# A change to a kernel

A Trainium2 kernel in Tile. Each change is traced through the code before it is run; then its result is given, and at the end why.

## The inputs

From the reference program:

~~~python
D_MODEL = 2048
BATCH = 1
SEQ = 512
DEPTH = 1
HEAD_DIM = 64
ATT_WIDTH = 1024
RWKV_WIDTH = 1024
MIX_WIDTH = ATT_WIDTH + RWKV_WIDTH
N_ATT_HEADS = ATT_WIDTH // HEAD_DIM
N_RWKV_HEADS = RWKV_WIDTH // HEAD_DIM
DIL_PATTERNS = ((128, 1), (512, 4), (2048, 16))
ATT_BLOCK = 128
ROPE_THETA = 10000.0
DECAY_LORA = 64
AAA_LORA = 64
GATE_LORA = 160
NORM_EPS = 1e-5
LNX_EPS = 64e-5
SHIFT_WIDTH = 3 * RWKV_WIDTH + DECAY_LORA + AAA_LORA + GATE_LORA
IN_WIDTH = 4 * ATT_WIDTH + SHIFT_WIDTH + RWKV_WIDTH
kernel_name = 'hymba_rwkv7_dilated_attention_hybrid'
_first_inputs = setup_inputs
_narrow_inputs = setup_inputs
~~~

The reference program's inputs, by name, type and shape:

~~~text
x: float32 [1, 512, 2048]
norm_g: float32 [1, 2048]
w_in: float32 [1, 2048, 8480]
shift_mu: float32 [1, 3360]
w0: float32 [1, 1024]
w2: float32 [1, 64, 1024]
a0: float32 [1, 1024]
a2: float32 [1, 64, 1024]
g2: float32 [1, 160, 1024]
k_k: float32 [1, 1024]
k_a: float32 [1, 1024]
r_k: float32 [1, 16, 64]
lnx_g: float32 [1, 1024]
lnx_b: float32 [1, 1024]
w_out: float32 [1, 2048, 2048]
final_g: float32 [2048]
~~~

## The kernel

This version passes the check below.

~~~python
import math
from contextlib import ExitStack
import numpy as np
import concourse.bass as bass
import concourse.tile as tile
from concourse import mybir
from concourse.masks import make_identity
from concourse._compat import with_exitstack
F32 = mybir.dt.float32
F32R = mybir.dt.float32r
I32 = mybir.dt.int32
AF = mybir.ActivationFunctionType
ALU = mybir.AluOpType
AX = mybir.AxisListType
PSUM = bass.MemoryType.PSUM
DRAM = bass.MemoryType.DRAM
P = 128
T = 512
D = 2048
KT = D // P
NP = 8
C = 64
NCH = T // C
KAPPA = math.exp(-0.5)
EPS = 1e-5
LNX_EPS = 64e-5
VB = 352
PV = {}
_o = 0
for _n, _c in (("mu", 25), ("mu_gl", 2), ("w0", 8), ("a0", 8), ("k_k", 8), ("k_a", 8),
               ("r_k", 8), ("lnx_g", 8), ("lnx_b", 8), ("norm_g", 16)):
    PV[_n] = _o
    _o += _c
NPV = _o
@with_exitstack
def hymba_kernel(ctx: ExitStack, tc: tile.TileContext, xT, x, wa, wb, wo, pv, w2a2, g2, fg,
                 cst, rope, amask, bmask, out):
    nc = tc.nc
    ctx.enter_context(tc.manual_schedule())
    V, S, G, TE = nc.vector, nc.scalar, nc.gpsimd, nc.tensor
    hp = ctx.enter_context(tc.tile_pool(name="hp", bufs=1))
    cp = ctx.enter_context(tc.tile_pool(name="cp", bufs=1))
    wp = ctx.enter_context(tc.tile_pool(name="wp", bufs=3))
    kp = ctx.enter_context(tc.tile_pool(name="kp", bufs=1))
    sp = ctx.enter_context(tc.tile_pool(name="sp", bufs=4))
    pm = ctx.enter_context(tc.tile_pool(name="pm", bufs=4, space=PSUM))
    pp = ctx.enter_context(tc.tile_pool(name="pp", bufs=4, space=PSUM))
    dp = ctx.enter_context(tc.tile_pool(name="dp", bufs=1, space=DRAM))
    K2N, K4N, RAWN, AHEAD = 22, 7, 2, 2
    def k2(shape, name, dt=F32):
        return kp.tile(shape, dt, tag="k2", bufs=K2N, name=name)
    def k4(shape, name, dt=F32):
        return kp.tile(shape, dt, tag="k4", bufs=K4N, name=name)
    def ps(name, shape=(P, 512)):
        return pp.tile(list(shape), F32, tag="ps", name=name)
    def small(shape, name, bufs=12, dt=F32):
        return sp.tile(shape, dt, tag=f"s{shape[1]}", bufs=bufs, name=name)
    pvt = cp.tile([P, NPV], F32, name="pvt")
    nc.scalar.dma_start(pvt, pv)
    def col(n, i):
        return pvt[:, PV[n] + i:PV[n] + i + 1]
    csts = cp.tile([P, 386], F32, name="csts")
    nc.scalar.dma_start(csts, cst)
    ident = csts[:, 0:128]
    maskmq = csts[:, 128:256]
    bones = csts[:, 256:384]
    hb2 = csts[:, 384:386]
    bmt = cp.tile([P, T], F32, name="bmt")
    nc.scalar.dma_start(bmt, bmask)
    dm = cp.tile([P, 256], F32, name="dm")
    nc.scalar.dma_start(dm, amask[:, 1280:1536])
    ones = cp.tile([P, P], F32, name="ones")
    V.memset(ones, 1.0)
    hw0 = cp.tile([P, 16], F32, name="hw0")
    V.tensor_scalar(hw0, pvt[:, PV["w0"]:PV["w0"] + 16], 0.5, None, ALU.mult)
    hth, htl = [], []
    rstd = cp.tile([P, T], F32, name="rstd")
    rtok = cp.tile([P, 4], F32, name="rtok")
    kt_b, xt_b = [], []
    def prologue():
        acc = k2([P, T], "acc")
        feed.load()
        for k in range(KT):
            xk = k2([P, T], f"xk{k}")
            nc.sync.dma_start(xk, xT[k])
            if k == 7:
                feed.load()
            hh = hp.tile([P, T], F32R, tag=f"hh{k}", name=f"hh{k}")
            hl = hp.tile([P, T], F32R, tag=f"hl{k}", name=f"hl{k}")
            S.activation(hh, xk, AF.Copy, scale=col("norm_g", k))
            V.scalar_tensor_tensor(hl, xk, col("norm_g", k), hh.bitcast(F32), ALU.mult, ALU.subtract)
            if k == 0:
                G.tensor_tensor(acc, xk, xk, ALU.mult)
                feed.split(0)
                feed.split(1)
            else:
                sq = k2([P, T], f"xsq{k}")
                S.activation(sq, xk, AF.Square)
                G.tensor_tensor(acc, acc, sq, ALU.add)
            if k == 7:
                feed.split(0)
                feed.split(1)
                feed.load()
                feed.load()
            hth.append(hh)
            htl.append(hl)
        start(rms(acc), 8.0)
        for i in range(2):
            kts = []
            for h in range(2):
                kt = cp.tile([P, NCH, C], F32, name=f"kt{i}{h}")
                G.tensor_copy(kt[H[h]], ident[H[h], H[h]][:, None, :].to_broadcast([64, NCH, C]))
                kts.append(kt)
            kt_b.append(kts)
            xt = cp.tile([P, NCH, C], F32, name=f"xtf{i}")
            G.memset(xt, 0.0)
            xt_b.append(xt)
    def rms(acc):
        pr = ps("pr")
        TE.matmul(pr, ones, acc, start=True, stop=True)
        V.tensor_scalar(rstd, pr, 1.0 / D, EPS, ALU.mult, ALU.add)
        prt = ps("prt")
        for t in range(4):
            TE.matmul(prt[:, t:t + 1], acc[:, t * P:(t + 1) * P], ones[:, 0:1], start=True, stop=True)
        V.tensor_scalar(rtok, prt[:, 0:4], 1.0 / D, EPS, ALU.mult, ALU.add)
        S.activation(rstd, rstd, AF.Sqrt)
        S.activation(rtok, rtok, AF.Sqrt)
        V.reciprocal(rstd, rstd)
        V.reciprocal(rtok, rtok)
        yield 0.9, 0.0
    chunks = []
    class Feeder:
        def __init__(self):
            self.loaded = self.split_done = self.taken = 0
            self.raw, self.hl = {}, {}
        def load(self):
            i = self.loaded
            if i >= len(chunks):
                return
            self.loaded += 1
            src, shape, name = chunks[i]
            n = shape[1] * shape[2]
            raw = wp.tile([P, 1024], F32, tag="raw", bufs=RAWN, name=f"raw{i}_{name}")
            nc.sync.dma_start(raw[:, :n].rearrange("p (a b) -> p a b", b=shape[2]), src)
            self.raw[i] = raw
        def split(self, part, nparts=2):
            i = self.split_done
            if i >= len(chunks) or i not in self.raw:
                return
            src, shape, name = chunks[i]
            n = shape[1] * shape[2]
            if part == 0:
                self.hl[i] = (wp.tile([P, 1024], F32R, tag="whi", name=f"whi{i}"),
                              wp.tile([P, 1024], F32R, tag="wlo", name=f"wlo{i}"))
            hi, lo = self.hl[i]
            sl = slice(part * n // nparts, (part + 1) * n // nparts)
            raw = self.raw[i]
            S.activation(hi[:, sl], raw[:, sl], AF.Copy)
            V.tensor_tensor(lo[:, sl], raw[:, sl], hi[:, sl].bitcast(F32), ALU.subtract)
            if part == nparts - 1:
                self.split_done += 1
                del self.raw[i]
        def get(self):
            i = self.taken
            self.taken += 1
            src, shape, name = chunks[i]
            n = shape[1] * shape[2]
            hi, lo = self.hl.pop(i)
            return (hi[:, :n].rearrange("p (a b) -> p a b", b=shape[2]),
                    lo[:, :n].rearrange("p (a b) -> p a b", b=shape[2]))
        def tick(self, j):
            if self.split_done < self.taken + AHEAD:
                if j in (1, 3):
                    self.split(j // 2)
            if j == 4 and self.loaded < self.split_done + RAWN:
                self.load()
    feed = Feeder()
    sides = []
    deferred = []
    def spend(us):
        for s_ in sides:
            s_[1] -= us
    def pump(us):
        spend(us)
        for s_ in list(sides):
            while s_[1] <= 0:
                try:
                    cost, wait = next(s_[0])
                except StopIteration:
                    sides.remove(s_)
                    break
                s_[1] = 0
                spend(cost)
                s_[1] = wait
    def start(gen, wait=0.0):
        sides.append([gen, wait])
    def after(n, fn):
        deferred.append([n, fn])
    def step(us):
        for d_ in list(deferred):
            d_[0] -= 1
            if d_[0] <= 0:
                deferred.remove(d_)
                d_[1]()
        pump(us)
    items = []
    def add_a(nt, name, fn):
        for kc in range(2):
            chunks.append((wa[nt, :, kc * 8:kc * 8 + 8, :], (P, 8, P), name))
        items.append(("a", name, fn))
    def add_v(b, fn):
        for kc in range(8):
            chunks.append((wb[b, :, kc * 2:kc * 2 + 2, :], (P, 2, VB), f"v{b}"))
        items.append(("v", b, fn))
    def add_o(nb, fn):
        for kc in range(8):
            chunks.append((wo[nb, :, kc * 2:kc * 2 + 2, :], (P, 2, 512), f"o{nb}"))
        items.append(("o", nb, fn))
    def add_call(fn):
        items.append(("c", None, fn))
    def run_main():
        for kind, name, fn in items:
            if kind == "c":
                fn()
            elif kind == "a":
                acc_ps = pm.tile([P, T], F32, tag="mm", name=f"mm_{name}")
                for kc in range(2):
                    hi, lo = feed.get()
                    for kk in range(8):
                        k = kc * 8 + kk
                        TE.matmul(acc_ps, hi[:, kk, :], hth[k], start=(k == 0), stop=False)
                        step(0.216)
                        TE.matmul(acc_ps, hi[:, kk, :], htl[k], start=False, stop=False)
                        step(0.216)
                        TE.matmul(acc_ps, lo[:, kk, :], hth[k], start=False, stop=(k == KT - 1))
                        feed.tick(kk)
                        step(0.216)
                after(2, lambda f=fn, a=acc_ps: f(a))
            else:
                n = VB if kind == "v" else 512
                pool, tag = (pp, "ps") if kind == "o" and name % 2 else (pm, "mm")
                acc_ps = [pool.tile([P, 512], F32, tag=tag, name=f"m{kind}{name}{t}") for t in range(4)]
                hs_, ls_ = (hth, htl) if kind == "v" else (mh, ml)
                for kc in range(8):
                    hi, lo = feed.get()
                    for kk in range(2):
                        k = kc * 2 + kk
                        for t in range(4):
                            o = acc_ps[t][:, 0:n]
                            tsl = slice(t * P, (t + 1) * P)
                            us = 0.216 * n / 512
                            TE.matmul(o, hs_[k][:, tsl], hi[:, kk, :], start=(k == 0), stop=False)
                            step(us)
                            TE.matmul(o, hs_[k][:, tsl], lo[:, kk, :], start=False, stop=False)
                            step(us)
                            TE.matmul(o, ls_[k][:, tsl], hi[:, kk, :], start=False, stop=(k == KT - 1))
                            feed.tick(kk * 4 + t)
                            step(us)
                after(2, lambda f=fn, a=acc_ps: f(a))
    def drain():
        while sides or deferred:
            step(1.0)
    def shift_evac(src, mu, name, rows=P, scaled=True):
        u = k2([P, T + 1], f"u_{name}")
        G.memset(u[:rows, 0:1], 0.0)
        if scaled:
            V.tensor_tensor(u[:rows, 1:T + 1], src, rstd[:rows], ALU.mult)
        else:
            S.copy(u[:rows, 1:T + 1], src)
        d = k2([P, T], f"d_{name}")
        G.tensor_tensor(d[:rows], u[:rows, 0:T], u[:rows, 1:T + 1], ALU.subtract)
        V.scalar_tensor_tensor(d[:rows], d[:rows], mu, u[:rows, 1:T + 1], ALU.mult, ALU.add)
        return d
    def flip_t(o, i, idn, row):
        if row == 0:
            TE.transpose(o, i, idn)
        else:
            TE.matmul(o, i, idn, start=True, stop=True)
    spill = {}
    def spill_out(key, t):
        d = dp.tile([P, T], F32, name=f"sp_{key}")
        nc.sync.dma_start(d, t)
        spill[key] = d
    H = [slice(0, 64), slice(64, 128)]
    state = {}
    scanned = set()
    def c3(t):
        return t.rearrange("p (c t) -> p c t", t=C)
    def pre(p, r, k, v):
        kt, xt = kt_b[p % 2], xt_b[p % 2]
        pc = slice(p * P, (p + 1) * P)
        wsl = cp.tile([P, P], F32, tag="w2a2s", bufs=2, name=f"w2a2_{p}")
        nc.sync.dma_start(wsl, w2a2[:, pc])
        kk = k2([P, T], f"kk{p}")
        S.activation(kk, k, AF.Copy, scale=col("k_k", p))
        sq = k2([P, T], f"sq{p}")
        S.activation(sq, kk, AF.Square)
        yield 0.0, 2.0
        pw = ps(f"pw{p}")
        TE.matmul(pw, wsl[0:64], tl[0:64], start=True, stop=True)
        sw = k2([P, T], f"sw{p}")
        S.activation(sw, pw, AF.Tanh, bias=hw0[:, p:p + 1], scale=0.5)
        V.tensor_scalar(sw, sw, 0.5, 0.5, ALU.mult, ALU.add)
        yield 0.86, 0.6
        pa = ps(f"pa{p}")
        TE.matmul(pa, wsl[64:128], tl[64:128], start=True, stop=True)
        a = k2([P, T], f"a{p}")
        S.activation(a, pa, AF.Tanh, bias=hw0[:, 8 + p:9 + p], scale=0.5)
        cum = k2([P, T], f"cum{p}")
        V.tensor_tensor_scan(cum, bmt, sw, 0.0, ALU.mult, ALU.add)
        V.tensor_scalar(a, a, 0.5, 0.5, ALU.mult, ALU.add)
        yield 0.86, 0.6
        pss = ps(f"pss{p}")
        TE.matmul(pss[0:2], hb2, sq, start=True, stop=True)
        W = k2([P, NCH, C + 1], f"W{p}")
        G.memset(W[:, :, 0:1], 1.0)
        S.activation(W[:, :, 1:C + 1], c3(cum), AF.Exp, scale=-KAPPA)
        wi = k2([P, NCH, C], f"wi{p}")
        S.activation(wi, c3(cum), AF.Exp, scale=KAPPA)
        sss = k2([2, T], f"sss{p}")
        S.copy(sss, pss[0:2])
        yield 0.86, 0.6
        ssd = dp.tile([2, T], F32, name=f"ssd{p}")
        nc.sync.dma_start(ssd, sss)
        ssb = sp.tile([P, 32], F32, tag="ssb", bufs=2, name=f"ssb{p}")
        for g in range(4):
            nc.sync.dma_start(ssb[32 * g:32 * g + 32, :], ssd.rearrange("h (b t) -> (h b) t", t=32))
        bt = k2([P, T], f"bt{p}")
        V.tensor_tensor(bt, kk, a, ALU.mult)
        while p >= 2 and p - 2 not in scanned:
            yield 0.0, 0.6
        wc = small([P, NCH], f"wc{p}")
        V.tensor_copy(wc[:, :, None], W[:, :, C:C + 1])
        F = [k4([P, NCH, P], f"F{h}_{p}") for h in range(2)]
        for h in range(2):
            G.tensor_tensor(F[h][H[h], :, C:P], c3(r)[H[h]], W[H[h], :, 1:C + 1], ALU.mult)
        for h in range(2):
            V.scalar_tensor_tensor(F[h][H[h], :, 0:C], c3(kk)[H[h]], -1.0, W[H[h], :, 0:C], ALU.mult, ALU.mult)
        V.tensor_tensor(c3(bt), c3(bt), wi, ALU.mult)
        yield 0.0, 1.3
        V.tensor_scalar(a, a, -1.0, col("k_a", p), ALU.add, ALU.mult)
        V.scalar_tensor_tensor(k, a, 1.0, k, ALU.add, ALU.mult)
        ktl = k2([P, T], f"ktl{p}")
        V.tensor_tensor(c3(ktl), c3(k), wi, ALU.mult)
        V.scalar_tensor_tensor(r, r, col("r_k", p), k, ALU.mult, ALU.mult)
        yield 0.0, 2.5
        mq = k4([P, NCH, P], f"mq{p}")
        mb = maskmq[:, None, :].to_broadcast([P, 4, P])
        for q in range(2):
            g1 = ps(f"g1_{p}{q}", (P, 4, P))
            for c4 in range(4):
                c = 4 * q + c4
                for h in range(2):
                    TE.matmul(g1[H[h], c4, :], bt[H[h], c * C:(c + 1) * C], F[h][H[h], c, :], start=True, stop=True)
            V.tensor_tensor(mq[:, 4 * q:4 * q + 4, :], g1, mb, ALU.mult)
            yield 1.0, 0.65
        md = dp.tile([2, NCH, 2, 32, 32], F32, name=f"md{p}")
        for h in range(2):
            for b in range(2):
                r0 = 64 * h + 32 * b
                nc.sync.dma_start(md[h, :, b].rearrange("c s t -> s c t"), mq[r0:r0 + 32, :, 32 * b:32 * b + 32])
        Mp = k4([P, 32, 32], f"Mp{p}")
        for g in range(4):
            nc.sync.dma_start(Mp[32 * g:32 * g + 32], md.rearrange("h c b s t -> (h c b) s t"))
        start(subst(p, Mp, ssb, xt), 6.0)
        for q in range(2):
            g2_ = ps(f"g2_{p}{q}", (P, 4, P))
            for c4 in range(4):
                c = 4 * q + c4
                for h in range(2):
                    TE.matmul(g2_[H[1 - h], c4, :], ktl[H[h], c * C:(c + 1) * C], F[h][H[h], c, :], start=True, stop=True)
            for h in range(2):
                V.tensor_tensor(F[h][H[1 - h], 4 * q:4 * q + 4, :], g2_[H[1 - h]], mb[H[1 - h]], ALU.mult)
            yield 1.0, 0.65
        A = [k2([P, NCH, C], f"A{h}_{p}") for h in range(2)]
        btok = k2([P, NCH, C], f"btok{p}")
        def tok(src, flip, name):
            t_ps = ps(name, (P, NCH, C))
            for c in range(NCH):
                for h in range(2):
                    ho = H[1 - h] if flip else H[h]
                    flip_t(t_ps[ho, c, :], src[H[h], c * C:(c + 1) * C], ident[H[h], H[h]], ho.start)
            return t_ps
        t_ps = tok(bt, False, f"tb{p}")
        S.copy(btok, t_ps)
        yield 0.8, 0.65
        t_ps = tok(ktl, True, f"tk{p}")
        for h in range(2):
            S.copy(kt[h][H[1 - h]], t_ps[H[1 - h]])
        yield 0.8, 0.65
        t_ps = tok(v, True, f"tv{p}")
        for h in range(2):
            S.copy(A[h][H[1 - h]], t_ps[H[1 - h]])
            G.memset(A[h][H[h], 0, :], 0.0)
        yield 0.8, 0.65
        pb = ps(f"pb{p}")
        TE.matmul(pb, bones, r, start=True, stop=True)
        bn = k2([P, T], f"bn{p}")
        V.tensor_tensor(bn, pb, v, ALU.mult)
        state[p] = dict(F=F, mq=mq, A=A, btok=btok, kt=kt, xt=xt, wc=wc, bn=bn)
        yield 0.86, 0.0
    def subst(p, Mp, ssb, xt):
        rn2 = sp.tile([P, 32], F32, tag="rn2", bufs=2, name=f"rn2_{p}")
        V.tensor_scalar(rn2, ssb, 1e-24, None, ALU.max)
        V.reciprocal(rn2, rn2)
        V.tensor_tensor(Mp, Mp, rn2[:, None, :].to_broadcast([P, 32, 32]), ALU.mult)
        XT = sp.tile([P, 8, 32], F32, tag="XT", bufs=2, name=f"XT{p}")
        tmp = sp.tile([P, 8, 32], F32, tag="Xtmp", bufs=2, name=f"Xtmp{p}")
        V.tensor_tensor(XT, dm.rearrange("p (c t) -> p c t", t=32), rn2[:, None, :].to_broadcast([P, 8, 32]), ALU.mult)
        yield 0.0, 1.5
        for j in range(31):
            n = 31 - j
            V.tensor_tensor(tmp[:, :, j + 1:32], XT[:, :, j:j + 1].to_broadcast([P, 8, n]),
                            Mp[:, j, j + 1:32][:, None, :].to_broadcast([P, 8, n]), ALU.mult)
            V.tensor_tensor(XT[:, :, j + 1:32], XT[:, :, j + 1:32], tmp[:, :, j + 1:32], ALU.add)
            if j % 2:
                yield 0.0, 0.6
        xd = dp.tile([2, NCH, 2, 32, 32], F32, name=f"xd{p}")
        xdf = xd.rearrange("h c b s t -> (h c b) s t")
        for g in range(4):
            nc.sync.dma_start(xdf[:, 8 * g:8 * g + 8, :], XT[32 * g:32 * g + 32])
        for h in range(2):
            for b in range(2):
                r0 = 64 * h + 32 * b
                nc.sync.dma_start(xt[r0:r0 + 32, :, 32 * b:32 * b + 32], xd[h, :, b].rearrange("c s t -> s c t"))
        yield 0.0, 7.0
        start(scan(p))
    HOP = 0.64
    def scan(p):
        st = state.pop(p)
        F, mq, A, btok, kt, xt, wc = (st[n] for n in ("F", "mq", "A", "btok", "kt", "xt", "wc"))
        Y = ps(f"Y{p}", (P, NCH, C))
        for c in range(NCH):
            sc = ps(f"sc{p}_{c}")
            for h in range(2):
                TE.matmul(sc[H[h], 0:64], F[h][:, c, 0:C], A[h][:, c, :], start=True, stop=True)
            R = small([P, C], f"R{p}_{c}")
            S.copy(R, sc[:, 0:64])
            yield 0.15, HOP
            for h in range(2):
                TE.matmul(sc[H[h], 64:128], xt[H[h], c, :], R[H[h]], start=True, stop=True)
            Tt = small([P, C], f"T{p}_{c}")
            V.tensor_copy(Tt, sc[:, 64:128])
            yield 0.15, HOP
            for h in range(2):
                TE.matmul(sc[H[h], 128:192], mq[64 * h:64 * h + 32, c, 0:C], Tt[64 * h:64 * h + 32, :], start=True, stop=True)
            Pt = small([P, C], f"P{p}_{c}")
            S.copy(Pt, sc[:, 128:192])
            yield 0.15, HOP
            for h in range(2):
                r0 = 64 * h + 32
                TE.matmul(sc[H[h], 192:256], xt[r0:r0 + 32, c, :], Pt[r0:r0 + 32, :], start=True, stop=True)
            U = small([P, C], f"U{p}_{c}")
            V.tensor_tensor(U, sc[:, 192:256], Tt, ALU.add)
            for h in range(2):
                TE.matmul(Y[H[h], c, :], F[h][:, c, C:P], A[h][:, c, :], start=True, stop=False)
            yield 0.3, HOP
            if c < NCH - 1:
                for h in range(2):
                    TE.matmul(sc[H[h], 256:320], kt[h][:, c, :], A[h][:, c, :], start=True, stop=False)
                for h in range(2):
                    TE.matmul(sc[H[h], 256:320], btok[H[h], c, :], U[H[h]], start=False, stop=True)
                V.tensor_scalar(A[0][H[0], c + 1, :], sc[H[0], 256:320], wc[H[0], c:c + 1], None, ALU.mult)
                S.activation(A[1][H[1], c + 1, :], sc[H[1], 256:320], AF.Copy, scale=wc[H[1], c:c + 1])
            for h in range(2):
                TE.matmul(Y[H[h], c, :], mq[H[h], c, C:P], U[H[h]], start=False, stop=True)
            yield 0.45, HOP
        scanned.add(p)
        mean = small([P, NCH], f"mean{p}")
        V.tensor_reduce(mean, Y, AX.X, ALU.add)
        V.tensor_scalar(mean, mean, -1.0 / 64, None, ALU.mult)
        yc = k2([P, NCH, C], f"yc{p}")
        V.tensor_tensor(yc, Y, mean[:, :, None].to_broadcast([P, NCH, C]), ALU.add)
        ysq = k2([P, NCH, C], f"ysq{p}")
        S.activation(ysq, yc, AF.Square)
        yield 0.0, 1.9
        var = small([P, NCH], f"var{p}")
        V.tensor_reduce(var, ysq, AX.X, ALU.add)
        V.tensor_scalar(var, var, 1.0 / 64, LNX_EPS, ALU.mult, ALU.add)
        yield 0.0, 0.6
        rs = yield from rsqrt(var, f"gn{p}")
        V.tensor_tensor(yc, yc, rs[:, :, None].to_broadcast([P, NCH, C]), ALU.mult)
        yield 0.0, 1.3
        pt = ps(f"yT{p}", (P, NCH, C))
        for c in range(NCH):
            for h in range(2):
                flip_t(pt[H[h], c, :], yc[H[h], c, :], ident[H[h], H[h]], 64 * h)
        yb = k2([P, T], f"yb{p}")
        S.activation(yb, pt.rearrange("p c t -> p (c t)"), AF.Identity, bias=col("lnx_b", p), scale=col("lnx_g", p))
        G.tensor_tensor(yb, yb, st["bn"], ALU.add)
        yield 0.8, 2.5
        spill_out(f"y{p}", yb)
    def rsqrt(vv, name):
        n = vv.shape[1]
        t = small([P, n], f"rt_{name}")
        y = small([P, n], f"ry_{name}")
        V.tensor_scalar(t.bitcast(I32), vv.bitcast(I32), 1, None, ALU.logical_shift_right)
        V.tensor_scalar(y.bitcast(I32), t.bitcast(I32), -1.0, float(0x5F3759DF), ALU.mult, ALU.add)
        for _ in range(4):
            V.tensor_tensor(t, y, y, ALU.mult)
            V.tensor_tensor(t, t, vv, ALU.mult)
            V.tensor_scalar(t, t, -0.5, 1.5, ALU.mult, ALU.add)
            V.tensor_tensor(y, y, t, ALU.mult)
            yield 0.0, 0.6
        return y
    rp, am = [], []
    def att_consts():
        for i in range(2):
            c_ = k2([P, T], f"rope{i}")
            nc.sync.dma_start(c_, rope[i])
            G.tensor_tensor(c_, c_, rstd, ALU.mult)
            rp.append(c_)
        for i, (o_, n_) in enumerate(((0, 384), (384, 384), (768, 512))):
            m_ = k2([P, T], f"am{i}")
            nc.sync.dma_start(m_[:, 0:n_], amask[:, o_:o_ + n_])
            am.append(m_)
    def att_mask(t):
        return (am[0][:, 0:128], am[0][:, 128:384], am[1][:, 0:384], am[2])[t]
    vt = []
    glt = {}
    def v_alloc():
        for t in range(4):
            vt.append(k4([P, 3 * VB], f"vt{t}"))
    def v_evac(b, acc_ps):
        for t in range(4):
            dst = vt[t][:, b * VB:(b + 1) * VB]
            if t % 2:
                S.activation(dst, acc_ps[t][:, 0:VB], AF.Copy, scale=rtok[:, t:t + 1])
            else:
                V.tensor_scalar(dst, acc_ps[t][:, 0:VB], rtok[:, t:t + 1], None, ALU.mult)
        if b == 2:
            start(gl32(), 1.5)
    def sig(dst, src):
        S.activation(dst, src, AF.Tanh, scale=0.5)
        V.tensor_scalar(dst, dst, 0.5, 0.5, ALU.mult, ALU.add)
    def gl32():
        pg = ps("pg32")
        for t in range(4):
            TE.transpose(pg[0:32, t * P:(t + 1) * P], vt[t][:, 1024:1056], ident)
        d = shift_evac(pg[0:32], col("mu_gl", 1)[0:32], "gl32", rows=32, scaled=False)
        g = cp.tile([32, T], F32, name="sgl32")
        sig(g, d[0:32])
        glt[1] = g
        yield 0.4, 0.0
    rots = {}
    def rope_evac(g, i, p_):
        j, half = divmod(i, 2)
        m = rots.setdefault((g, j), {})
        if half == 0:
            for n, rr in ((0, 0), (3, 1)):
                m[n] = k2([P, T], f"m{n}_{g}{j}")
                V.tensor_tensor(m[n], p_, rp[rr], ALU.mult)
        else:
            for n, rr in ((1, 1), (2, 0)):
                m[n] = k2([P, T], f"m{n}_{g}{j}")
                V.tensor_tensor(m[n], p_, rp[rr], ALU.mult)
            G.tensor_tensor(m[0], m[0], m[1], ALU.subtract)
            G.tensor_tensor(m[2], m[2], m[3], ALU.add)
            start(assemble(g, j, (m[0], m[2])), 3.5)
    pairs = {}
    def assemble(g, j, rot):
        nm = "qk"[j]
        raws = []
        for pr_ in range(2):
            raw_ = k2([P, T], f"{nm}a_{g}{pr_}")
            for h in range(2):
                for i in range(2):
                    s0 = 32 * (2 * pr_ + h)
                    d0 = 64 * h + 32 * i
                    nc.sync.dma_start(raw_[d0:d0 + 32, :], rot[i][s0:s0 + 32, :])
            raws.append(raw_)
        yield 0.0, 4.5
        for pr_ in range(2):
            hi = k2([P, T], f"{nm}h_{g}{pr_}", F32R)
            S.activation(hi, raws[pr_], AF.Copy)
            lo = k2([P, T], f"{nm}l_{g}{pr_}", F32R)
            V.tensor_tensor(lo, raws[pr_], hi.bitcast(F32), ALU.subtract)
            pairs.setdefault(2 * g + pr_, {}).update({(nm, 0): hi, (nm, 1): lo})
            yield 0.0, 1.0
        if j == 1:
            start(att(g))
    def att(g):
        units = [(2 * g + pr_, t) for pr_ in range(2) for t in range(4)]
        po, ssb_, pts = {}, {}, {}
        for u in range(len(units) + 2):
            cost = 0.0
            if u < len(units):
                pair, t = units[u]
                tl_ = pairs[pair]
                n = max(256, 128 * (t + 1))
                nv = 128 * (t + 1)
                tsl = slice(t * P, (t + 1) * P)
                for h in range(2):
                    sc = ps(f"s{pair}{h}{t}")
                    TE.matmul(sc[:, 0:n], tl_["q", 0][H[h], tsl], tl_["k", 0][H[h], 0:n], start=True, stop=False)
                    TE.matmul(sc[:, 0:n], tl_["q", 0][H[h], tsl], tl_["k", 1][H[h], 0:n], start=False, stop=False)
                    TE.matmul(sc[:, 0:n], tl_["q", 1][H[h], tsl], tl_["k", 0][H[h], 0:n], start=False, stop=True)
                    ss = k2([P, T], f"ss{pair}{h}{t}")
                    nm = small([P, 1], f"nm{pair}{h}{t}")
                    V.tensor_tensor_reduce(ss[:, 0:nv], sc[:, 0:nv], att_mask(t), -0.125, 3.0e38,
                                           ALU.add, ALU.min, accum_out=nm)
                    den = small([P, 1], f"den{pair}{h}{t}")
                    S.activation(ss[:, 0:nv], ss[:, 0:nv], AF.Exp, bias=nm, scale=-1.0, accum_out=den)
                    ssb_[u, h] = (ss, den)
                    cost += 3 * n * 0.00042
            if 1 <= u <= len(units):
                pair, t = units[u - 1]
                nv = 128 * (t + 1)
                for h in range(2):
                    ss, den = ssb_.pop((u - 1, h))
                    pt = ps(f"pt{pair}{h}{t}")
                    for j in range(t + 1):
                        TE.transpose(pt[:, j * P:(j + 1) * P], ss[:, j * P:(j + 1) * P], ident)
                    pts_ = k2([P, T], f"pts{pair}{h}{t}")
                    S.copy(pts_[:, 0:nv], pt[:, 0:nv])
                    pts[u - 1, h] = pts_
                    cost += 0.11 * (t + 1)
            if u >= 2:
                pair, t = units[u - 2]
                tsl = slice(t * P, (t + 1) * P)
                if t == 0:
                    po[pair] = pm.tile([P, T], F32, tag="mm", name=f"po{pair}")
                for j in range(t + 1):
                    for h in range(2):
                        hd = (2 * pair + h) * 64
                        TE.matmul(po[pair][H[h], tsl], vt[j][:, hd:hd + 64], pts[u - 2, h][:, j * P:(j + 1) * P],
                                  start=(j == 0), stop=(j == t))
                    cost += 0.25
                del pts[u - 2, 0], pts[u - 2, 1]
                if t == 3:
                    o = k2([P, T], f"o{pair}")
                    S.copy(o, po.pop(pair))
                    spill_out(f"o{pair}", o)
            yield cost, 1.6
            if u < len(units):
                for h in range(2):
                    ss, den = ssb_[u, h]
                    nv = 128 * (units[u][1] + 1)
                    V.reciprocal(den, den)
                    V.tensor_scalar(ss[:, 0:nv], ss[:, 0:nv], den, None, ALU.mult)
            yield 0.0, 1.6
    g128 = cp.tile([P, T], F32, name="sgl128")
    def gl128_evac(p_):
        sig(g128, shift_evac(p_, col("mu_gl", 0), "gl128"))
    mix = [None] * 16
    yl = {}
    def fetch_y(idx, key):
        y = k2([P, T], f"yl{idx}")
        nc.sync.dma_start(y, spill[key])
        yl[idx] = y
    def gate_g(p):
        pc = slice(p * P, (p + 1) * P)
        ga = cp.tile([P, P], F32, tag="g2a", bufs=2, name=f"g2a{p}")
        gb = cp.tile([32, P], F32, tag="g2b", bufs=2, name=f"g2b{p}")
        nc.sync.dma_start(ga, g2[0:128, pc])
        nc.sync.dma_start(gb, g2[128:160, pc])
        fetch_y(8 + p, f"y{p}")
        yield 0.0, 4.0
        pg = ps(f"pg{p}")
        TE.matmul(pg, ga, g128, start=True, stop=False)
        TE.matmul(pg, gb, glt[1], start=False, stop=True)
        V.tensor_tensor(yl[8 + p], yl[8 + p], pg, ALU.mult)
        yield 1.8, 0.0
    def gate(idx, z_ps):
        y = yl.pop(idx)
        z = k2([P, T], f"zz{idx}")
        V.tensor_tensor(z, z_ps, rstd, ALU.mult)
        th = k2([P, T], f"zt{idx}")
        S.activation(th, z, AF.Tanh, scale=0.5)
        V.scalar_tensor_tensor(th, th, 1.0, z, ALU.add, ALU.mult)
        V.scalar_tensor_tensor(y, th, 0.5, y, ALU.mult, ALU.mult)
        mix[idx] = y
    KO = list(range(8, 16)) + list(range(8))
    mh, ml = [], []
    def mix_split():
        for i, f in enumerate(KO):
            h_ = hp.tile([P, T], F32R, tag=f"hh{i}", name=f"mh{f}")
            l_ = hp.tile([P, T], F32R, tag=f"hl{i}", name=f"ml{f}")
            S.activation(h_, mix[f], AF.Copy)
            V.tensor_tensor(l_, mix[f], h_.bitcast(F32), ALU.subtract)
            mh.append(h_)
            ml.append(l_)
    fgt = []
    ssq = cp.tile([P, 16], F32, name="ssq")
    yt, xr = {}, {}
    def out_evac(nb, acc_ps):
        for t in range(4):
            y = k2([P, 512], f"y{nb}{t}")
            nc.sync.dma_start(y, x[t * P:(t + 1) * P, nb * 512:(nb + 1) * 512])
            xr[nb, t] = y
        for t in range(4):
            y = xr[nb, t]
            V.tensor_tensor(y, y, acc_ps[t], ALU.add)
            sqo = k4([P, 512], f"sqo{nb}{t}")
            S.activation(sqo, y, AF.Square, accum_out=ssq[:, t * 4 + nb:t * 4 + nb + 1])
            yt[t, nb] = y
    def final():
        for t in range(4):
            rs_ = small([P, 1], f"rs{t}")
            V.tensor_reduce(rs_, ssq[:, 4 * t:4 * t + 4], AX.X, ALU.add)
            V.tensor_scalar(rs_, rs_, 1.0 / D, EPS, ALU.mult, ALU.add)
            S.activation(rs_, rs_, AF.Sqrt)
            V.reciprocal(rs_, rs_)
            for nb in range(4):
                y = yt[t, nb]
                V.scalar_tensor_tensor(y, y, rs_, fgt[nb], ALU.mult, ALU.mult)
                nc.sync.dma_start(out[t * P:(t + 1) * P, nb * 512:(nb + 1) * 512], y)
    rkv = {}
    tlh = {}
    def lora_evac(p_):
        t_ = shift_evac(p_, col("mu", 24), "lora")
        S.activation(t_[0:64], t_[0:64], AF.Tanh)
        nonlocal tl
        tl = t_
    def rkv_evac(p, which, mi, p_):
        rkv[p, which] = shift_evac(p_, col("mu", mi), f"{which}{p}")
        if which == "v":
            start(pre(p, rkv.pop((p, "r")), rkv.pop((p, "k")), rkv.pop((p, "v"))), 1.0)
    tl = None
    add_a(0, "lora", lora_evac)
    for p in range(NP):
        add_a(1 + 8 + p, f"k{p}", lambda a, p=p: rkv_evac(p, "k", 8 + p, a))
        add_a(1 + p, f"r{p}", lambda a, p=p: rkv_evac(p, "r", p, a))
        add_a(1 + 16 + p, f"v{p}", lambda a, p=p: rkv_evac(p, "v", 16 + p, a))
    add_call(v_alloc)
    for b in range(3):
        add_v(b, lambda a, b=b: v_evac(b, a))
    add_call(att_consts)
    for g in range(4):
        for i in range(4):
            add_a(25 + 4 * g + i, f"qk{g}{i}", lambda a, g=g, i=i: rope_evac(g, i, a))
    add_a(41, "gl128", gl128_evac)
    for p in range(NP):
        add_call(lambda p=p: start(gate_g(p), 3.0))
        add_a(50 + p, f"z{8 + p}", lambda a, p=p: gate(8 + p, a))
    for p in range(NP):
        add_call(lambda p=p: fetch_y(p, f"o{p}"))
        add_a(42 + p, f"z{p}", lambda a, p=p: gate(p, a))
    def pre_out():
        drain()
        mix_split()
        for nb in range(4):
            f_ = k2([P, 512], f"fg{nb}")
            nc.sync.dma_start(f_, fg[nb * 512:(nb + 1) * 512][None, :].to_broadcast([P, 512]))
            fgt.append(f_)
    add_call(pre_out)
    for nb in range(4):
        add_o(nb, lambda a, nb=nb: out_evac(nb, a))
    prologue()
    run_main()
    drain()
    final()
def _consts():
    i = np.arange(P)
    cst = np.zeros((P, 386), np.float32)
    cst[:, 0:128] = np.eye(P)
    s = (i % 64)[:, None]
    t = np.arange(64)[None, :]
    cst[:, 128:192] = t > s
    cst[:, 192:256] = t >= s
    cst[:, 256:384] = (i[:, None] // 64) == (i[None, :] // 64)
    cst[:, 384:386] = (i[:, None] // 64) == np.arange(2)[None, :]
    inv = (np.float32(10000.0) ** (-np.arange(0, 64, 2, dtype=np.float32) / np.float32(64))).astype(np.float32)
    ang = np.arange(T, dtype=np.float32)[:, None] * inv[None, :]
    rope = np.stack([np.tile(np.cos(ang).T, (4, 1)), np.tile(np.sin(ang).T, (4, 1))]).astype(np.float32)
    am = np.zeros((P, 1536), np.float32)
    o = 0
    for tt in range(4):
        tq = (tt * P + i)[:, None]
        sk = np.arange(128 * (tt + 1))[None, :]
        d = tq - sk
        c = ((d >= 0) & (d <= 128)).astype(np.float64) + ((d >= 0) & (d % 4 == 0)) + ((d >= 0) & (d % 16 == 0))
        am[:, o:o + 128 * (tt + 1)] = np.where(c > 0, 8.0 * np.log(np.maximum(c, 1.0)), -1e30)
        o += 128 * (tt + 1)
    cg = (i // 32)[:, None, None]
    cc = np.arange(8)[None, :, None]
    t32 = np.arange(32)[None, None, :]
    am[:, 1280:1536] = (t32 == cg * 8 + cc).reshape(P, 256)
    bm = np.ones((P, T), np.float32)
    bm[:, ::C] = 0.0
    return cst, rope, am, bm
def _layout(inp):
    f = {k: np.asarray(v) for k, v in inp.items()}
    A = 1024
    w = f["w_in"][0]
    base = 4 * A
    cols = []
    lo0 = base + 3 * A
    cols.append(np.arange(lo0, lo0 + 128))
    for blk in range(3):
        for p in range(8):
            cols.append(base + blk * A + p * P + np.arange(P))
    h4 = np.arange(4)[:, None]
    i32 = np.arange(32)[None, :]
    for g in range(4):
        for j in range(2):
            for half in range(2):
                cols.append((j * A + (4 * g + h4) * 64 + half * 32 + i32).reshape(-1))
    cols.append(np.arange(lo0 + 128, lo0 + 256))
    for p in range(8):
        cols.append(3 * A + p * P + np.arange(P))
    zr = base + 3 * A + 288
    for p in range(8):
        cols.append(zr + p * P + np.arange(P))
    nt = len(cols)
    cols = np.concatenate(cols)
    wa = w[:, cols].reshape(KT, P, nt, P).transpose(2, 1, 0, 3)
    vcols = np.concatenate([2 * A + np.arange(A), lo0 + 256 + np.arange(32)])
    wb = w[:, vcols].reshape(KT, P, 3, VB).transpose(2, 1, 0, 3)
    wo = f["w_out"][0].reshape(KT, P, 4, 512)
    wo = wo[list(range(8, 16)) + list(range(8))].transpose(2, 1, 0, 3)
    mu = f["shift_mu"][0]
    pv = np.zeros((P, NPV), np.float32)
    def put(n, i, v):
        pv[:len(v), PV[n] + i] = v
    for i in range(24):
        put("mu", i, mu[i * P:(i + 1) * P])
    put("mu", 24, mu[3072:3200])
    put("mu_gl", 0, mu[3200:3328])
    put("mu_gl", 1, mu[3328:3360])
    for n in ("w0", "a0", "k_k", "k_a", "lnx_g", "lnx_b"):
        for i in range(8):
            put(n, i, f[n][0][i * P:(i + 1) * P])
    rk = f["r_k"][0].reshape(-1)
    for i in range(8):
        put("r_k", i, rk[i * P:(i + 1) * P])
    for i in range(16):
        put("norm_g", i, f["norm_g"][0][i * P:(i + 1) * P])
    x = f["x"][0]
    cst, rope, am, bm = _consts()
    arrs = dict(xT=x.T.reshape(KT, P, T), x=x, wa=wa, wb=wb, wo=wo, pv=pv,
                w2a2=np.concatenate([f["w2"][0], f["a2"][0]], 0), g2=f["g2"][0], fg=f["final_g"],
                cst=cst, rope=rope, amask=am, bmask=bm)
    return {k: np.ascontiguousarray(v) for k, v in arrs.items()}
def kernel(**inputs):
    import concourse.bacc as _bacc
    from concourse.bass_utils import run_bass_kernel_spmd as _run
    arrs = _layout(inputs)
    nc = _bacc.Bacc("TRN2", target_bir_lowering=False, num_devices=1)
    arrays, args = {}, []
    for name, a in arrs.items():
        arrays[f"in_{name}_dram"] = a
        args.append(nc.dram_tensor(f"in_{name}_dram", a.shape, mybir.dt.from_np(a.dtype), kind="ExternalInput").ap())
    args.append(nc.dram_tensor("out_0_dram", (T, D), F32, kind="ExternalOutput").ap())
    with tile.TileContext(nc) as tc:
        hymba_kernel(tc, *args)
    r = _run(nc, [arrays], core_ids=[0])
    return np.asarray(r.results[0]["out_0_dram"]).reshape(1, T, D)
~~~

## The check

Each version is built for the chip and then run in the instruction-level simulator with its race detector on. The run must end, and the outputs must be finite and agree with the reference within bounds. A version can fail by a data race, a semaphore race, a deadlock, NaN or inf, wrong values, a read of memory that it has not written, or a refusal by the build. The simulator fills memory that was never written with NaN and refuses most reads of bytes that still belong to an earlier tile. Tile gives a tile its slot at its first write; tiles of one tag take their slots in the order in which the code first writes them, while other ready work may be reordered; a deadlock over slots is found when the kernel is built.

## Change 1, to the kernel above

~~~diff
--- before.py
+++ after.py
@@ -46,7 +46,7 @@
     pm = ctx.enter_context(tc.tile_pool(name="pm", bufs=4, space=PSUM))
     pp = ctx.enter_context(tc.tile_pool(name="pp", bufs=4, space=PSUM))
     dp = ctx.enter_context(tc.tile_pool(name="dp", bufs=1, space=DRAM))
-    K2N, K4N, RAWN, AHEAD = 22, 7, 2, 2
+    K2N, K4N, RAWN, AHEAD = 22, 8, 2, 2
     def k2(shape, name, dt=F32):
         return kp.tile(shape, dt, tag="k2", bufs=K2N, name=name)
     def k4(shape, name, dt=F32):
@@ -238,6 +238,8 @@
                 after(2, lambda f=fn, a=acc_ps: f(a))
             else:
                 n = VB if kind == "v" else 512
+                while deferred and kind == "v":
+                    deferred.pop(0)[1]()
                 pool, tag = (pp, "ps") if kind == "o" and name % 2 else (pm, "mm")
                 acc_ps = [pool.tile([P, 512], F32, tag=tag, name=f"m{kind}{name}{t}") for t in range(4)]
                 hs_, ls_ = (hth, htl) if kind == "v" else (mh, ml)
@@ -399,22 +401,22 @@
         V.tensor_tensor(bn, pb, v, ALU.mult)
         state[p] = dict(F=F, mq=mq, A=A, btok=btok, kt=kt, xt=xt, wc=wc, bn=bn)
         yield 0.86, 0.0
+    SUBX = 7.0
     def subst(p, Mp, ssb, xt):
         rn2 = sp.tile([P, 32], F32, tag="rn2", bufs=2, name=f"rn2_{p}")
         V.tensor_scalar(rn2, ssb, 1e-24, None, ALU.max)
         V.reciprocal(rn2, rn2)
         V.tensor_tensor(Mp, Mp, rn2[:, None, :].to_broadcast([P, 32, 32]), ALU.mult)
-        XT = sp.tile([P, 8, 32], F32, tag="XT", bufs=2, name=f"XT{p}")
-        tmp = sp.tile([P, 8, 32], F32, tag="Xtmp", bufs=2, name=f"Xtmp{p}")
+        XT = sp.tile([P, 8, 32], F32, tag="XT", bufs=1, name=f"XT{p}")
+        tmp = sp.tile([P, 8, 32], F32, tag="Xtmp", bufs=1, name=f"Xtmp{p}")
         V.tensor_tensor(XT, dm.rearrange("p (c t) -> p c t", t=32), rn2[:, None, :].to_broadcast([P, 8, 32]), ALU.mult)
         yield 0.0, 1.5
         for j in range(31):
             n = 31 - j
-            V.tensor_tensor(tmp[:, :, j + 1:32], XT[:, :, j:j + 1].to_broadcast([P, 8, n]),
+            G.tensor_tensor(tmp[:, :, j + 1:32], XT[:, :, j:j + 1].to_broadcast([P, 8, n]),
                             Mp[:, j, j + 1:32][:, None, :].to_broadcast([P, 8, n]), ALU.mult)
-            V.tensor_tensor(XT[:, :, j + 1:32], XT[:, :, j + 1:32], tmp[:, :, j + 1:32], ALU.add)
-            if j % 2:
-                yield 0.0, 0.6
+            G.tensor_tensor(XT[:, :, j + 1:32], XT[:, :, j + 1:32], tmp[:, :, j + 1:32], ALU.add)
+            yield 0.0, SUB0 + SUB1 * n
         xd = dp.tile([2, NCH, 2, 32, 32], F32, name=f"xd{p}")
         xdf = xd.rearrange("h c b s t -> (h c b) s t")
         for g in range(4):
@@ -423,44 +425,57 @@
             for b in range(2):
                 r0 = 64 * h + 32 * b
                 nc.sync.dma_start(xt[r0:r0 + 32, :, 32 * b:32 * b + 32], xd[h, :, b].rearrange("c s t -> s c t"))
-        yield 0.0, 7.0
+        yield 0.0, SUBX
         start(scan(p))
-    HOP = 0.64
+    HOP, SUB0, SUB1 = 0.86, 0.40, 0.04
     def scan(p):
+        while p not in state:
+            yield 0.0, 0.6
         st = state.pop(p)
         F, mq, A, btok, kt, xt, wc = (st[n] for n in ("F", "mq", "A", "btok", "kt", "xt", "wc"))
+        xn = k2([P, T], f"xn{p}")
+        V.transpose(xn, xt.rearrange("p c t -> p (c t)"))
+        yield 0.0, 1.0
+        zp = ps(f"zp{p}", (P, NCH, C))
+        for c in range(NCH):
+            for h in range(2):
+                r0 = 64 * h
+                TE.matmul(zp[r0 + 32:r0 + 64, c, 0:32], mq[r0:r0 + 32, c, 32:64], xn[r0:r0 + 32, c * C:c * C + 32],
+                          start=True, stop=True)
+        zs = k2([P, NCH, 32], f"zs{p}")
+        S.copy(zs[32:64], zp[32:64, :, 0:32])
+        V.tensor_copy(zs[96:128], zp[96:128, :, 0:32])
+        yield 1.0, 1.1
+        for c in range(NCH):
+            for h in range(2):
+                r0 = 64 * h
+                TE.matmul(zp[r0:r0 + 32, c, 32:64], zs[r0 + 32:r0 + 64, c, :], xt[r0 + 32:r0 + 64, c, 32:64],
+                          start=True, stop=True)
+        S.copy(xt[0:32, :, 32:64], zp[0:32, :, 32:64])
+        V.tensor_copy(xt[64:96, :, 32:64], zp[64:96, :, 32:64])
+        yield 1.0, 1.1
         Y = ps(f"Y{p}", (P, NCH, C))
         for c in range(NCH):
             sc = ps(f"sc{p}_{c}")
             for h in range(2):
                 TE.matmul(sc[H[h], 0:64], F[h][:, c, 0:C], A[h][:, c, :], start=True, stop=True)
-            R = small([P, C], f"R{p}_{c}")
+            R = small([P, C], f"R{p}_{c}", bufs=4)
             S.copy(R, sc[:, 0:64])
             yield 0.15, HOP
             for h in range(2):
                 TE.matmul(sc[H[h], 64:128], xt[H[h], c, :], R[H[h]], start=True, stop=True)
-            Tt = small([P, C], f"T{p}_{c}")
-            V.tensor_copy(Tt, sc[:, 64:128])
-            yield 0.15, HOP
-            for h in range(2):
-                TE.matmul(sc[H[h], 128:192], mq[64 * h:64 * h + 32, c, 0:C], Tt[64 * h:64 * h + 32, :], start=True, stop=True)
-            Pt = small([P, C], f"P{p}_{c}")
-            S.copy(Pt, sc[:, 128:192])
-            yield 0.15, HOP
-            for h in range(2):
-                r0 = 64 * h + 32
-                TE.matmul(sc[H[h], 192:256], xt[r0:r0 + 32, c, :], Pt[r0:r0 + 32, :], start=True, stop=True)
-            U = small([P, C], f"U{p}_{c}")
-            V.tensor_tensor(U, sc[:, 192:256], Tt, ALU.add)
+            U = small([P, C], f"U{p}_{c}", bufs=4)
+            S.copy(U, sc[:, 64:128])
             for h in range(2):
                 TE.matmul(Y[H[h], c, :], F[h][:, c, C:P], A[h][:, c, :], start=True, stop=False)
-            yield 0.3, HOP
             if c < NCH - 1:
                 for h in range(2):
                     TE.matmul(sc[H[h], 256:320], kt[h][:, c, :], A[h][:, c, :], start=True, stop=False)
+            yield 0.45, HOP
+            if c < NCH - 1:
                 for h in range(2):
                     TE.matmul(sc[H[h], 256:320], btok[H[h], c, :], U[H[h]], start=False, stop=True)
-                V.tensor_scalar(A[0][H[0], c + 1, :], sc[H[0], 256:320], wc[H[0], c:c + 1], None, ALU.mult)
+                S.activation(A[0][H[0], c + 1, :], sc[H[0], 256:320], AF.Copy, scale=wc[H[0], c:c + 1])
                 S.activation(A[1][H[1], c + 1, :], sc[H[1], 256:320], AF.Copy, scale=wc[H[1], c:c + 1])
             for h in range(2):
                 TE.matmul(Y[H[h], c, :], mq[H[h], c, C:P], U[H[h]], start=False, stop=True)
~~~

### Trace

1. The hunks in order.
   - `K4N` 7→8: tag `k4`.
   - `run_main`: callbacks in `deferred` run before a `v` item takes its four `mm` banks.
   - `subst`: `XT` and `Xtmp` go to `bufs=1`; the 31-trip loop moves from V to G and yields every trip with `SUB0 + SUB1 * n`.
   - `SUBX` replaces the literal 7.0; `HOP` goes to 0.86.
   - `scan`: it waits for `state`, adds `xn`, `zs` (tag `k2`) and `zp` (tag `ps`), and fills `xt[0:32, :, 32:64]` and its twin at 64:96.
   - Chunk loop: `Tt` and `Pt` disappear, `U` is one product, tag `s64` has 4 slots, and `A[0]` is written by S.

2. SBUF bytes per partition.
   - `k2`: the largest tile is `W`, 8·65·4 = 2080, so 22 slots take 45760.
   - `k4`: the largest is `vt`, 1056·4 = 4224, so 8 slots take 33792.
   - `hp`: 32·2048 = 65536. `wp`: 8192 + 24576 = 32768.
   - `cp`: 416+1568+2048+1024+512+64+2048+32+8192+4096+1024+2048+2048+1024+1024+64 = 27232.
   - `sp`: 384 (s8) + 1024 (s64) + 256 + 256 + 1024 + 1024 + 384 (s1) = 4352.
   - The sum is 209440. The Trainium skill, on SBUF size, gives about 208 KiB = 212992. The kernel fits with about 3,400 to spare.

3. Names. `HOP, SUB0, SUB1` are assigned after `def subst`, but the generators first run from `run_main()`, at the end of the function. All are bound by then.

4. Is the new algebra the old one? `xt` holds T00ᵀ and T11ᵀ as lhsT, and `mq[r0:r0+32, c, 32:64]` is L10ᵀ. `V.transpose` works on 32×32 blocks, so `xn[r0:r0+32, c*C:c*C+32]` is T00. The first product is (L10ᵀ)ᵀ·T00 = L10·T00 in rows r0+32..r0+63. The second is (L10·T00)ᵀ·T11ᵀ = (T11·L10·T00)ᵀ, put in `xt[0:32, :, 32:64]`. Then `xt`ᵀR gives T00·R0 and T11·L10·T00·R0 + T11·R1, exactly what `Tt`, `Pt` and `U` gave. The 1/norm² factor is inside XT in both versions, so the values agree.

5. Does anything unwritten get read? `xt_b` tiles are memset whole, so the full transpose reads defined bytes. The off-diagonal block left by pair p-2 is transposed too, but that block of `xn` is not used. `zs` is written at 32:64 and 96:128, and only those rows are lhsT. `zp` columns 0:32 are read in those same rows, and columns 32:64 in rows 0:32 and 64:96. Every read has its writer.

6. PSUM. `zp` is 8·64·4 = 2048 bytes, one bank. Heads 0 and 1 use row tiles 0 and 64 and write quadrants 1 and 3, then row tiles 32 and 96 and quadrants 0 and 2. The skill's PSUM page measures the collision per bank and quadrant, and these pairs differ in quadrant. The two stages target different quadrants too, and the second depends on `zs`. All of these are single matmuls with `start=True`. In `sc`, the `kt` group opens at 256:320 after the 64:128 product, and no other `start=True` enters that bank before the `btok` matmul. `Y` has the same order as before: start, then accumulation for the same c.

7. Pool work. Every G operand is SBUF (`XT`, `tmp`, `Mp`), and each trip reads and writes the same partitions, so no core reads another core's output. `tmp` on one slot is the same tile for the whole pair.

8. Can `XT{p+1}` be first written before `XT{p}`'s last use in program order? Waits round up to steps of 0.216. Trips n = 31..1 take 165 steps, and the initial 1.5 takes 7: 172 steps = 37.2. The shortest start-to-start distance is pair 0 to 1: 144·0.216 = 31.1 plus `pre` costs 9.84, about 40.9. The single slot is free in time, by about 3.7.

9. `ps` tag, four slots. The only tiles held over a yield are `Y` with one `sc`, or `zp` earlier. Up to the end of its chunk loop a scan runs 1.1 + 4.6 + 8·3.64 ≈ 35, less than 40.9, so these parts of two scans do not overlap. Two held banks plus one of `pre` fit in four. For `s64`, only `R` and `U` are live.

10. `k2`, 22 slots. Near the busiest point: `tl` 1; pair p+1's `A`, `A`, `btok`, `bn` 4; pair p 4; pair p+2's `r, k, v, kk, a, W, wi, sss, bt` 9. That is 18. A following evacuation adds about 2. `xn` and `zs` come when the older pair has let go. The count stays below 22.

11. `k4` between pairs. `F{p+2}` sits behind `while p >= 2 and p - 2 not in scanned`. At that point `F`, `F`, `mq` and `Mp` of pair p are finished, so 4 + 4 = 8 suffices even with a slow `Mp`.

12. `k4` against `vt`. `v_evac(0)` now runs before item v1 and writes four `vt` tiles that live to the end of attention. Pair 7 holds `F`, `F`, `mq`, `Mp` (its `subst` runs from 21 to 59 after its start). Is pair 6 done by then? If not, the writes of `vt` wait on uses issued later: a deadlock. Seven slots would not hold 4 + 4; eight do, provided scan 6 has issued its last `mq` read.

13. In pump time (main steps plus costs), `pre` reaches `Mp` near 15.6, `subst` starts near 21.7 and ends near 58.8, scan starts near 66, and its last `mq` read is near 100. Pair 7 starts about 30.7 + 9.84 + 11.2 = 51.7 after pair 6, so that read falls near 48.3 after pair 7 starts. `v_evac(0)` comes after 192·0.1485 = 28.5, plus `pre` 9.84, plus scan costs about 10, plus 0.8 of scan 5's tail: 49.1. The order holds by roughly 0.8, which is inside the rounding of this hand count. The immediate pop rather than `after(2)` makes the evacuation slightly earlier. This is not closed with certainty.

14. Other queue waits. `while p not in state` is satisfied: `state[p]` is set near 23, long before 66. `subst(p+2)` DMAs into `xt` come after scan p. Early pops for v0 shorten the hold on `mm` banks, and `v_alloc` writes nothing.

15. Weighing. Values, coverage, banks and bytes all close. The one exposed place is the `vt` allocation against pair 6's `k4` tiles, where the margin is thin but positive, and `K4N = 8` matches exactly the 4 + 4 needed. The riskiest new access is the write of `xt[0:32, :, 32:64]`, closed by the product order of step 4 and the tile dependency on `xt`. The forecast is a pass, with a deadlock over `k4` slots as the main alternative.

Verdict before the run: it passes the check (chance of passing: 66 in 100).

### Result

The version deadlocked.

~~~text
DeadlockException: Deadlock detected!
Tile XT1_1254 (needed by I-1256, InstTensorTensor from kernel.py::412) is waiting for a slot of tag 'XT' of pool 'sp' (bufs=1); all of that tag's slots are held by XT0_812.
If the tiles on a line above must be live at the same time, raise bufs= for their tag or give some of them another tag.
  line 860, in kernel: with tile.TileContext(nc) as tc:
~~~

## Why change 1 failed

Another version passed the same check. Against the failing version (the hunks that bear on the fault; 4 others are left out):

~~~diff
--- before.py
+++ after.py
@@ -285,7 +285,7 @@
         spill[key] = d
     H = [slice(0, 64), slice(64, 128)]
     state = {}
-    scanned = set()
+    scanned, solved = set(), set()
     def c3(t):
         return t.rearrange("p (c t) -> p c t", t=C)
     def pre(p, r, k, v):
@@ -403,6 +403,8 @@
         yield 0.86, 0.0
     SUBX = 7.0
     def subst(p, Mp, ssb, xt):
+        while p >= 1 and p - 1 not in solved:
+            yield 0.0, 0.6
         rn2 = sp.tile([P, 32], F32, tag="rn2", bufs=2, name=f"rn2_{p}")
         V.tensor_scalar(rn2, ssb, 1e-24, None, ALU.max)
         V.reciprocal(rn2, rn2)
@@ -417,6 +419,7 @@
                             Mp[:, j, j + 1:32][:, None, :].to_broadcast([P, 8, n]), ALU.mult)
             G.tensor_tensor(XT[:, :, j + 1:32], XT[:, :, j + 1:32], tmp[:, :, j + 1:32], ALU.add)
             yield 0.0, SUB0 + SUB1 * n
+        solved.add(p)
         xd = dp.tile([2, NCH, 2, 32, 32], F32, name=f"xd{p}")
         xdf = xd.rearrange("h c b s t -> (h c b) s t")
         for g in range(4):
@@ -737,6 +750,9 @@
         add_a(1 + 8 + p, f"k{p}", lambda a, p=p: rkv_evac(p, "k", 8 + p, a))
         add_a(1 + p, f"r{p}", lambda a, p=p: rkv_evac(p, "r", p, a))
         add_a(1 + 16 + p, f"v{p}", lambda a, p=p: rkv_evac(p, "v", 16 + p, a))
+    NZ = 4
+    for p in range(NZ):
+        add_a(42 + p, f"z{p}", lambda a, p=p: gate(p, a))
     add_call(v_alloc)
     for b in range(3):
         add_v(b, lambda a, b=b: v_evac(b, a))
~~~

The message says that `XT1_1254` needs the single `XT` slot while `XT0_812` holds it. The cause is `bufs=1` on `XT` together with the slower loop. `subst(1)` issues its first write, `V.tensor_tensor(XT, dm.rearrange(...` , before `subst(0)` has issued its remaining updates and the DMAs that read `XT0`. Under `tc.manual_schedule()` every engine keeps the written order; those stand later in it and end up behind work that waits for this V write, so the slot is never freed. That rule comes from the message, the stated slot behaviour and the written order that `tc.manual_schedule()` keeps.

The arithmetic is in pump steps of 0.216. The new waits `SUB0 + SUB1 * n` round up to 165 steps, plus 7 for the 1.5, making 172. Pair 1 repeats pair 0's path 144 steps later. Costs of `pre` could close the gap of 28 steps, but `pump` sets `s_[1] = 0` on every resumption, so overshoot is thrown away. Counted by hand, they save 19 steps in all: 13 before `XT1` is first written and 6 after. `XT0` thus ends about 9 steps late.

Before the change the loop had 15 yields of 0.6, about 52 steps in all, and two slots.

The repair adds `solved` and `while p >= 1 and p - 1 not in solved:`. `solved.add(p)` precedes the `xdf` DMAs, but no yield separates them, so all uses of `XT` are issued before the next pair starts. That cures the order for any timing.

On a chip. The build stops while the instructions are being ordered, so no program exists and nothing reaches a chip.

The trace in hindsight. Step 8 went wrong. It asked the right question, then closed it with "The single slot is free in time, by about 3.7". Its 172 steps are right. The error is adding the whole 9.84 of `pre` costs to 31.1, as if each cost shortened the loop in full.

`while s_[1] <= 0` followed by `s_[1] = 0` discards the excess. With waits falling from 1.64 to 0.44, costs of 0.8 to 1.0 often land when little wait remains. Pair 1's three costs of 0.86 arrive near steps 96 to 102, and its others from step 124 on, where a trip takes only 3 or 4 steps.

Step 9 reused 40.9. Step 13 builds on the same clock, so its margin of 0.8 proves nothing. Step 15 then called the `vt` allocation the one exposed place and left the `XT` slot out of the weighing. The message names no `k4` tile. The passing version still writes `vt` in `v_evac`, but puts four `z` items ahead of `v_alloc`; whether the old order would have deadlocked there was not run.

To carry over. When a tag drops to one slot in generators interleaved by a budget such as `pump`, simulate the budget with its rounding and its reset to 0, and look for an explicit guard that orders one user's last use before the next one's first write. A margin from summed costs does not close the question.
